# A change to a kernel

A Trainium2 kernel in Tile. Each change is traced through the code before it is run; then its result is given, and at the end why.

## The inputs

From the reference program:

~~~python
D_MODEL = 1024
BATCH = 1
SEQ = 512
DEPTH = 1
GRID_W = 64
CTX_LEN = 256
N_MOD = 6
EPS = 1e-6
RW_HEAD_DIM = 64
RW_HEADS = (D_MODEL // 2) // RW_HEAD_DIM
RW_WIDTH = RW_HEADS * RW_HEAD_DIM
RW_DECAY_LORA = 64
RW_AAA_LORA = 64
RW_GATE_LORA = 128
RW_GN_EPS = 1e-5 * RW_HEAD_DIM
CONV_K = 3
HG_KEY_DIM = 64
HG_VAL_DIM = 64
HG_HEADS = (D_MODEL // 2) // HG_VAL_DIM
HG_KWIDTH = HG_HEADS * HG_KEY_DIM
HG_VWIDTH = HG_HEADS * HG_VAL_DIM
HG_CHUNK = 32
D_MIX = RW_WIDTH + HG_VWIDTH
IN_SPLITS = (RW_WIDTH, RW_WIDTH, RW_WIDTH, 2 * RW_DECAY_LORA, 2 * RW_AAA_LORA, RW_GATE_LORA,
             HG_KWIDTH, HG_KWIDTH, HG_KWIDTH, HG_VWIDTH, HG_VWIDTH)
P_IN = sum(IN_SPLITS)
N_EXPERTS = 64
N_GROUPS = 8
TOPK_GROUPS = 4
TOP_K = 8
D_EXPERT = D_MODEL // 4
D_SHARED = D_MODEL // 4
ROUTE_SCALE = 2.5
MOE_BLOCK = 256
kernel_name = 'hybrid_rwkv7_hgrn2_moe_dit_layer'
~~~

The reference program's inputs, by name, type and shape:

~~~text
x: float32 [1, 512, 1024]
c: float32 [1, 1024]
ctx: float32 [1, 256, 1024]
c_ctx: float32 [1024]
w_mod: float32 [1, 1024, 6144]
b_mod: float32 [1, 6144]
norm1_g: float32 [1, 1024]
norm2_g: float32 [1, 1024]
w_in: float32 [1, 1024, 4480]
rw_conv: float32 [1, 3, 3, 1536]
rw_w0: float32 [1, 2, 512]
rw_w2: float32 [1, 2, 64, 512]
rw_a0: float32 [1, 2, 512]
rw_a2: float32 [1, 2, 64, 512]
rw_g2: float32 [1, 128, 512]
rw_k_k: float32 [1, 512]
rw_k_a: float32 [1, 512]
rw_r_k: float32 [1, 8, 64]
rw_lnx_g: float32 [1, 512]
rw_lnx_b: float32 [1, 512]
hg_lb_logits: float32 [2, 2, 512]
hg_norm_g: float32 [1, 64]
w_out: float32 [1, 1024, 1024]
router_w: float32 [1, 1024, 64]
router_b: float32 [1, 64]
exp_w_gate: float32 [1, 64, 1024, 256]
exp_w_up: float32 [1, 64, 1024, 256]
exp_w_down: float32 [1, 64, 256, 1024]
sh_w_gate: float32 [1, 1024, 256]
sh_w_up: float32 [1, 1024, 256]
sh_w_down: float32 [1, 256, 1024]
final_norm_g: float32 [1024]
~~~

## The kernel

This version passes the check below. Parts that the changes do not touch are left out, as marked.

~~~python
import math
from contextlib import ExitStack
import concourse.bass as bass
import concourse.tile as tile
from concourse import mybir
from concourse._compat import with_exitstack
F32 = mybir.dt.float32
FR = mybir.dt.float32r
BF = mybir.dt.bfloat16
I32 = mybir.dt.int32
U8 = mybir.dt.uint8
AF = mybir.ActivationFunctionType
OP = mybir.AluOpType
PSUM = bass.MemoryType.PSUM
D = 1024
SEQ = 512
CTX = 256
NT = SEQ + CTX
# ... lines 19 to 27 stand in the diff
@with_exitstack
def hybrid_layer(ctx, tc, x, c, xctx, c_ctx, w_mod, b_mod, norm1_g, norm2_g, w_in, rw_conv, rw_w0, rw_w2,
                 rw_a0, rw_a2, rw_g2, rw_k_k, rw_k_a, rw_r_k, rw_lnx_g, rw_lnx_b, hg_lb_logits, hg_norm_g,
                 w_out, router_w, router_b, exp_w_gate, exp_w_up, exp_w_down, sh_w_gate, sh_w_up, sh_w_down,
                 final_norm_g, out, dbg=None):
    nc = tc.nc
    act, dve, pool, pe = nc.scalar, nc.vector, nc.gpsimd, nc.tensor
    dbg = dbg or {}
    def bc(ap, shape):
        return ap.to_broadcast(shape)
    def dram2(t, off, dims):
        return bass.AP(tensor=t.tensor, offset=t.offset + off, ap=[list(d) for d in dims])
    const = ctx.enter_context(tc.tile_pool(name="const", bufs=1))
    fa = ExitStack()
    psc = [fa.enter_context(tc.tile_pool(name="psA", bufs=1, space=PSUM))]
    def psb(tag, name):
        return psc[0].tile([128, 512], F32, name=name, tag=tag, bufs=2)
# ... lines 45 to 48 left out
    jp = const.tile([128, 128], I32)
    pool.iota(jp, pattern=[[1, 128]], base=0, channel_multiplier=-1)
    ident = const.tile([128, 128], F32)
    dve.tensor_scalar(ident, jp, 0.0, None, op0=OP.is_equal)
    pidx_i = const.tile([128, 1], I32)
    pool.iota(pidx_i, pattern=[[1, 1]], base=0, channel_multiplier=1)
    pidx = const.tile([128, 1], F32)
    dve.tensor_copy(pidx, pidx_i)
    hm = const.tile([128, 2], F32)
    dve.tensor_scalar(hm[:, 0:1], pidx, 64.0, None, op0=OP.is_lt)
    dve.tensor_scalar(hm[:, 1:2], pidx, 64.0, None, op0=OP.is_ge)
# ... lines 60 to 65 left out
    dve.scalar_tensor_tensor(p64, hm[:, 1:2], -64.0, pidx, op0=OP.mult, op1=OP.add)
    col_i = const.tile([128, 64], I32)
# ... lines 68 to 76 left out
    for d in range(2):
        m = mk1
        if d == 0:
            dve.tensor_scalar(m[:, 0:64], colf, p64, None, op0=OP.is_gt)
            dve.tensor_scalar(m[:, 64:128], colf, p64, None, op0=OP.is_ge)
        else:
            for q0, pp in ((0, rp64), (64, p64)):
                s = slice(q0, q0 + 64)
                dve.tensor_scalar(m[s, 0:64], colf[s], pp[s], None, op0=OP.is_gt)
# ... lines 86 to 94 left out
    for d in range(2):
# ... lines 96 to 104 left out
        hgm.append(m)
    vr = const.tile([128, 128], F32, tag="rows")
# ... lines 107 to 124 left out
    pe.transpose(p[:, 0:128], vr, ident)
    dve.tensor_copy(vc, p[:, 0:128])
    cvr = const.tile([128, 128], F32, tag="rows")
# ... lines 128 to 133 left out
    pe.transpose(p[:, 0:128], cvr, ident)
    act.activation(cv, p[:, 0:128], AF.Copy)
# ... lines 136 to 142 left out
    for l in range(2):
        dve.tensor_tensor(lv[:, :, :, 1 + l], l3[:, :, l, :], lv[:, :, :, 0], OP.subtract)
# ... lines 145 to 161 left out
    dve.tensor_scalar(p32[:, 0:1], pidx, 32.0, None, op0=OP.is_ge)
    for q in (64.0, 96.0):
        dve.tensor_scalar(p32[:, 1:2], pidx, q, None, op0=OP.is_ge)
        dve.tensor_tensor(p32[:, 0:1], p32[:, 0:1], p32[:, 1:2], OP.add)
    dve.scalar_tensor_tensor(p32[:, 1:2], p32[:, 0:1], -32.0, pidx, op0=OP.mult, op1=OP.add)
# ... lines 167 to 171 left out
    dram = ctx.enter_context(tc.tile_pool(name="dram", bufs=1, space=bass.MemoryType.DRAM))
    def dt(name, shape):
        return dram.tile(list(shape), F32, name=name)
    WCT = {False: 64, True: 128}
    PKW = {lat: 256 + 6 * w + 128 for lat, w in WCT.items()}
    KT_d = {j: dt(f"kt{j}", (128, NT)) for j in range(4)}
    RT_d = {j: dt(f"rt{j}", (128, SEQ)) for j in range(4)}
    VT_d = {j: dt(f"vt{j}", (128, NT)) for j in range(4)}
    PK_d = {(j, lat): dt(f"pk{j}_{int(lat)}", (NCH - NCC if lat else NCC, 128, PKW[lat]))
            for j in range(4) for lat in (False, True)}
    VR_d = {j: dt(f"vr{j}", (NT, 128)) for j in range(4)}
    BN_d = {j: dt(f"bn{j}", (128, SEQ)) for j in range(4)}
    GT_d = {j: dt(f"gt{j}", (128, SEQ)) for j in range(4)}
    MR_d = dt("modrow", (1, 4 * D))
    H2_d = dt("h2", (SEQ, D))
    X1_d = dt("x1", (SEQ, D))
    ACC = dt("acc", (SEQ + 128, D))
    TB = dram.tile([64 * CAP, 4], F32, name="tb")
    fy = ExitStack()
    pers = fy.enter_context(tc.tile_pool(name="pers", bufs=1, side="right"))
    y_rw = pers.tile([128, 4, SEQ], F32)
    y_hg = pers.tile([128, 4, SEQ], F32)
    fw = ExitStack()
    rwc = fw.enter_context(tc.tile_pool(name="rwc", bufs=1, side="right"))
    PC = rwc.tile([128, 4, 2, NCH], F32)
    fh = ExitStack()
    hp = fh.enter_context(tc.tile_pool(name="hp", bufs=1))
    hTh = hp.tile([128, 8, NT], FR)
    hTl = hp.tile([128, 8, NT], FR)
    wp = fh.enter_context(tc.tile_pool(name="wp", bufs=2, reuse_waits="tile"))
    modc = const.tile([128, 16, 2], F32)
    with ExitStack() as es:
        mp = es.enter_context(tc.tile_pool(name="mp", bufs=2))
        xp = es.enter_context(tc.tile_pool(name="xp", bufs=6))
        hT = mp.tile([128, 8, NT], F32, name="hT", bufs=1)
        xts = []
        for t in range(6):
            src = xctx if t < 2 else x
            r0 = t if t < 2 else t - 2
            xt = xp.tile([128, D], F32, name="xt")
            nc.sync.dma_start(xt, dram2(src, r0 * 128 * D, [[D, 128], [1, D]]))
            xts.append(xt)
        ssx = const.tile([128, 6, 2], F32)
        for t in range(6):
            sq = xp.tile([128, D], F32, name="sq", bufs=2)
            act.activation(sq, xts[t], AF.Square, accum_out=ssx[:, t, 0:1])
# ... lines 218 to 221 left out
            for h in range(2):
                pt = prw("p_xt")
                for q in range(4):
                    kt = h * 4 + q
                    pe.transpose(pt[:, q * 128:q * 128 + 128], xts[t][:, kt * 128:kt * 128 + 128], ident)
                act.activation(hT[:, h * 4:h * 4 + 4, t * 128:t * 128 + 128],
                               pt.rearrange("p (q n) -> p q n", q=4), AF.Copy)
        pc = prw("p_modc")
        for m in range(4):
            pm = pmm("p_mod")
            for h in range(2):
                wm = mp.tile([128, 4, 512], F32, name="wm", bufs=3)
                nc.sync.dma_start(wm, dram2(w_mod, m * 512 + h * 512 * 6144, [[6144, 128], [128 * 6144, 4], [1, 512]]))
                for kt in (0, 2, 1, 3):
                    g = 2 * h + kt // 2
                    pe.matmul(pm[32 * g:32 * g + 32, :], sil[:, 4 * h + kt, :], wm[:, kt, :], start=(kt % 2 == 0),
                              stop=(kt % 2 == 1))
            mr = mp.tile([128, 512], F32, name="mr")
            act.activation(mr, pm, AF.Copy)
# ... lines 241 to 247 left out
                                 op0=OP.add, op1=OP.mult)
        for kt in range(8):
            for r, s in ((0, slice(CTX, NT)), (1, slice(0, CTX))):
                sc1, sh1 = modc[:, 8 + kt, r:r + 1], modc[:, kt, r:r + 1]
                act.activation(hTh[:, kt, s], hT[:, kt, s], AF.Identity, scale=sc1, bias=sh1)
                dve.tensor_scalar(hT[:, kt, s], hT[:, kt, s], sc1, sh1, op0=OP.mult, op1=OP.add)
            dve.tensor_tensor(hTl[:, kt], hT[:, kt], hTh[:, kt].bitcast(F32), OP.subtract)
    with tc.tile_pool(name="dfl", bufs=1, side="right", reuse_waits="tile") as dp:
        NR = 64 * CAP // 128
        ri = dp.tile([128, NR], I32)
        pool.iota(ri, pattern=[[1, NR]], base=0, channel_multiplier=NR)
        dve.tensor_scalar(ri, ri, 127, None, op0=OP.bitwise_and)
        dfl = dp.tile([128, NR, 4], F32)
        pool.memset(dfl, 0.0)
        dve.tensor_scalar(dfl[:, :, 2], ri, float(SEQ), None, op0=OP.add)
# ... lines 263 to 270 stand in the diff
    def wsplit():
        m = mseq[len(wsp)]
        w = wp.tile([128, 8, 128], F32, name="w_raw", bufs=3)
        nc.sync.dma_start(w, dram2(w_in, m * 128, [[4480, 128], [128 * 4480, 8], [1, 128]]))
        wh = wp.tile([128, 8, 128], FR, name="w_hi")
        wl = wp.tile([128, 8, 128], FR, name="w_lo")
        act.activation(wh, w, AF.Copy)
        dve.tensor_tensor(wl, w, wh.bitcast(F32), OP.subtract)
        wsp.append((m, wh, wl))
    pn_ = [0]
    def proj(m, with_ctx):
        i = pn_[0]
        pn_[0] += 1
        while len(wsp) < min(i + 2, len(mseq)):
            wsplit()
        assert wsp[i][0] == m
        _, wh, wl = wsp[i]
        out_ = []
        for nm, s in (("p_lat", slice(CTX, NT)), ("p_ctx", slice(0, CTX)))[:1 + with_ctx]:
            p = pmm(nm)
            for kt in range(8):
                o = p[:, 0:s.stop - s.start]
                pe.matmul(o, wh[:, kt, :], hTh[:, kt, s], start=(kt == 0), stop=False)
                pe.matmul(o, wl[:, kt, :], hTh[:, kt, s], start=False, stop=False)
                pe.matmul(o, wh[:, kt, :], hTl[:, kt, s], start=False, stop=(kt == 7))
            out_.append(o)
        return out_ if with_ctx else (out_[0], None)
    def evac(dst, pl, pc_, func=AF.Copy):
        act.activation(dst[:, CTX:], pl, func)
        if pc_ is not None:
            act.activation(dst[:, 0:CTX], pc_, func)
# ... lines 302 to 313 left out
    def tok_major(src, dst, alloc):
        for g0, g1 in ((0, 4), (4, 6)):
            pt = alloc("p_tok")
            for g in range(g0, g1):
                pe.transpose(pt[:, (g - g0) * 128:(g - g0) * 128 + 128], src[:, g * 128:g * 128 + 128], ident)
            act.activation(dst[:, g0:g1].rearrange("p g v -> p (g v)"), pt[:, 0:(g1 - g0) * 128], AF.Copy)
    def hgrn_pair(j):
        NG6 = NT // 128
        hq = hqs[j % 2]
        qg = hq.tile([128, 2, SEQ], F32, name="qg")
        for i, m, sc_ in ((0, 15 + j, 0.125), (1, 31 + j, 1.0)):
            pl, _ = proj(m, False)
            act.activation(qg[:, i], pl, AF.Sigmoid)
            dve.scalar_tensor_tensor(qg[:, i], pl, sc_, qg[:, i], op0=OP.mult, op1=OP.mult)
        qs, gs = qg[:, 0], qg[:, 1]
        Vt = hq.tile([128, NG6, 128], F32, name="Vt")
        pl, pcx = proj(27 + j, True)
        iT = hq.tile([128, NT], F32, name="iT")
        evac(iT, pl, pcx)
# ... lines 333 to 335 left out
        for d in range(2):
            ck = hq.tile([128, 2, NT], F32, name="ck")
            pl, pcx = proj(19 + 4 * d + j, True)
# ... lines 339 to 341 left out
            for s_, pp_ in ((slice(CTX, NT), pl), (slice(0, CTX), pcx)):
                act.activation(sp[:, s_], pp_, AF.Sigmoid)
                act.activation(ck[:, 1, s_], pp_, AF.Sigmoid, scale=-1.0)
            act.activation(sp, sp, AF.Ln, scale=olb, bias=lbc)
# ... lines 346 to 355 left out
            dve.tensor_tensor(e1, cl, bc(cum[:, 8:24, mid:mid + 1], [128, 16, 32]), OP.subtract)
            k0 = hq.tile([128, 16, 32], F32, name="k0")
            act.activation(k0, e1, AF.Exp, scale=-1.0)
# ... lines 359 to 367 left out
            dve.tensor_tensor(ke, bc(cum[:, :, end:end + 1], [128, 24, 32]), cum, OP.subtract)
# ... lines 369 to 372 left out
            pre = hq.tile([128, NG6, 4], F32, name="pre")
            suf = hq.tile([128, NG6, 4], F32, name="suf")
            Dg = hq.tile([128, NG6], F32, name="Dg")
            pool.memset(pre[:, :, o4[0]:o4[0] + 1], 1.0)
            pool.memset(suf[:, :, o4[3]:o4[3] + 1], 1.0)
            for a in range(3):
                u, v_ = o4[a], o4[a + 1]
                dve.tensor_tensor(pre[:, :, v_], pre[:, :, u], D4[:, :, u], OP.mult)
# ... lines 381 to 384 left out
            dve.tensor_tensor(q3, qe, bc(pre[:, 2:].rearrange("p g n -> p (g n)")[:, :, None], [128, 16, 32]), OP.mult)
# ... lines 386 to 401 left out
            kr_ = slice(32 * ksec, 32 * ksec + 64)
            e1_ = e1.rearrange("p a b -> p (a b)")
            for g in (0, 2):
                for h in range(2):
                    r = slice(64 * h, 64 * h + 64)
# ... lines 407 to 409 left out
                    p2 = pa[:, 384:512].rearrange("p (g i) -> p g i", g=2)
                    for i in range(2):
                        gs_ = slice((g + i) * 128, (g + i) * 128 + 128)
# ... lines 413 to 415 left out
                        pe.matmul(p2[kr_, i], k2[r, g + i].rearrange("p n b -> p (n b)"),
# ... lines 417 to 419 left out
                    for n in range(2):
                        r0 = 64 * n + 32 * (1 - odd)
                        c0 = 64 * n + 32 * odd
                        act.activation(Pv[r0:r0 + 32, :, c0:c0 + 32], p1[r0:r0 + 32, :, n, :], AF.Copy)
                    c0 = 32 * qsec
                    act.activation(Pv[kr_, :, c0:c0 + 64], p2[kr_], AF.Copy)
# ... lines 426 to 428 left out
            order = [0, 1, 2, 3, 4, 5] if d == 0 else [1, 0, 5, 4, 3, 2]
            st = hq.tile([128, NG6, 128], F32, name="hst")
            pool.memset(st, 0.0)
            for i, g in enumerate(order[:5]):
                pkv = psb('c', "p_kv")
                pe.matmul(pkv[:, 0:128], k3t[:, g, :], Vt[:, g, :], start=True, stop=True)
                nx = order[i + 1]
                for h in range(2):
                    r = slice(64 * h, 64 * h + 64)
# ... lines 438 to 443 left out
            po = psb('c', "p_o")
            for g in range(4):
                s = slice(g * 128, g * 128 + 128)
                pe.matmul(po[:, s], st[:, 2 + g, :], q3[:, s], start=True, stop=False)
                for h in range(2):
                    r = slice(64 * h, 64 * h + 64)
                    pe.matmul(po[r, s], Vt[:, 2 + g, r], Pg[:, g, h, :], start=False, stop=True)
            if d == 0:
                act.activation(y, po, AF.Copy)
            else:
                dve.tensor_tensor(y, y, po, OP.add)
        osq = hq.tile([128, SEQ], F32, name="osq", tag="e1")
        act.activation(osq, y, AF.Square)
# ... lines 457 to 469 left out
    hqs = [fq.enter_context(tc.tile_pool(name="hqa", bufs=1, side="right", reuse_waits="tile"))]
    fv = ExitStack()
    cvp = fv.enter_context(tc.tile_pool(name="cvp", bufs=2, side="right", reuse_waits="tile"))
# ... lines 473 to 490 left out
    def conv(m, dst, with_ctx):
        pl, pcx = proj(m, with_ctx)
        rw_, rc_ = raws[rawn[0] % 2]
        rawn[0] += 1
        k_ = lambda tap: cv[:, tap * 12 + m:tap * 12 + m + 1]
# ... lines 496 to 502 left out
        act.activation(dl, p3, AF.Copy, scale=k_(4))
# ... lines 504 to 519 left out
    def rw_cols(j):
        for m, t, ctx_ in ((4 + j, KT_d, True), (j, RT_d, False), (8 + j, VT_d, True)):
            dst = cvp.tile([128, NT if ctx_ else SEQ], F32, name="cdst")
# ... lines 523 to 527 left out
    st_ = [{} for _ in range(4)]
    def rw_head(j):
# ... lines 530 to 533 left out
        sq = pp.tile([128, NT], F32, name="sqk", tag="b_")
        act.activation(sq, kT, AF.Square, scale=V('kk', j))
# ... lines 536 to 558 left out
        st_[j].update(kT=kT, rT=rT, kk=kk, kds=[])
# ... lines 560 to 592 left out
        act.activation(a_, a_, AF.Identity, scale=V('ka', j), bias=omka[:, j:j + 1])
        yield
        act.activation(cs, cs, AF.Exp, scale=KAPPA)
# ... lines 596 to 602 left out
        for c0, c1 in parts:
# ... lines 604 to 610 left out
        for c0, c1 in parts:
# ... lines 612 to 619 left out
        st_[j][d] = bk, ar
        yield
    def pk(j, lat, f0, f1, rows=slice(0, 128)):
# ... lines 623 to 625 left out
        return bass.AP(tensor=t.tensor, offset=t.offset + rows.start * W + f0,
                       ap=[[W, rows.stop - rows.start], [128 * W, n], [1, f1 - f0]])
    def blk(t, d, q):
        return bass.AP(tensor=t.tensor, offset=t.offset + (d * 2 + q) * NCH * 2 * 1024,
                       ap=[[32, 32], [1024, 2 * NCH], [1, 32]])
    def rw_scores(j, d):
        bk, ar = st_[j][d]
        SA = st_[j]["SA"]
# ... lines 634 to 660 left out
        for n in range(0, NCH, 4):
            pt = psb("s", "p_kb")
# ... lines 663 to 683 left out
    def rw_systems(j):
        SA = st_[j]["SA"]
# ... lines 686 to 710 left out
    def rw_merge(j):
# ... lines 712 to 717 left out
        NH = NCH // 2
# ... lines 719 to 721 left out
        for n0 in (0, NH):
            n1 = n0 + NH
            p1 = psb("s", "p_m1")
            p2 = psb("s", "p_m2")
            nk = NH * 64
# ... lines 727 to 747 left out
    pl, pcx = proj(12, True)
    evac(twd, pl, pcx, AF.Tanh)
    pl, pcx = proj(13, True)
    evac(adt, pl, pcx)
    pl, _ = proj(14, False)
    act.activation(sgd, pl, AF.Sigmoid)
    for j in range(4):
        pg = prw("p_gate")
# ... lines 756 to 759 left out
    def rw_chain(j):
# ... lines 761 to 764 left out
        for n0, n1 in ((0, NCC), (NCC, NCH)):
            for d in range(2):
                c0 = step_chunk(n0, d)
                ap = bass.AP(tensor=v.tensor, offset=v.offset + c0 * 8192, ap=[[128, 64], [8192 - 16384 * d, n1 - n0], [1, 128]])
                ldq.dma_start(Wv[64 - 64 * d:128 - 64 * d, n0:n1, d, :], ap)
        for n in range(NCH):
            cns = [step_chunk(n, d) for d in range(2)]
            lat = n >= NCC
            last = n == NCH - 1
# ... lines 774 to 784 left out
            for d in range(2):
                r = slice(64 * d, 64 * d + 64)
                rv = slice(64 - 64 * d, 128 - 64 * d)
# ... lines 788 to 795 left out
            act.activation(Rs, pR[:, 0:128], AF.Copy)
            pU = psb(tg, "p_u")
            for d in range(2):
                r = slice(64 * d, 64 * d + 64)
# ... lines 800 to 802 left out
                if d == 0:
                    act.activation(W[r, d, :], pU[r, 0:128], AF.Copy)
# ... lines 805 to 807 left out
            if not last:
# ... lines 809 to 814 left out
                for h in range(2):
                    o = slice(64 * h, 64 * h + 64)
# ... lines 817 to 821 left out
            if lat:
# ... lines 823 to 829 left out
                for d in range(2):
                    t0 = (cns[d] - NCC) * 64
                    yv = y_rw[:, j, t0:t0 + 64]
                    if n < NCC + 4:
                        act.activation(yv, pY[:, d * 64:d * 64 + 64], AF.Copy)
# ... lines 835 to 837 left out
            if not last:
                S = Sn
        bon = cp.tile([128, SEQ], F32, name="bon", bufs=1)
# ... lines 841 to 844 left out
        dve.tensor_tensor(y, y, pm, OP.subtract)
        sq = cp.tile([128, SEQ], F32, name="gsq", tag="gte", bufs=1)
        act.activation(sq, y, AF.Square)
        pq = psb(tg, "p_var")
        pe.matmul(pq, bones64, sq, start=True, stop=True)
        dve.tensor_scalar(sq, pq, GN_EPS, None, op0=OP.add)
        act.activation(sq, sq, AF.Sqrt)
        dve.reciprocal(sq, sq)
        dve.tensor_tensor(y, y, sq, OP.mult)
        dve.tensor_scalar(y, y, V('lg', j), V('lb', j), op0=OP.mult, op1=OP.add)
        gt = cp.tile([128, SEQ], F32, name="gte", tag="gte", bufs=1)
# ... lines 856 to 858 left out
    def mod_rows():
        for m in range(4, 12):
            pm = psb("h", "p_mod2")
            for half in range(2):
# ... lines 863 to 865 left out
                for kt in (0, 2, 1, 3):
                    g = 2 * half + kt // 2
                    pe.matmul(pm[32 * g:32 * g + 32, :], sil[:, 4 * half + kt, :], wm[:, kt, :],
                              start=(kt % 2 == 0), stop=(kt % 2 == 1))
            mr = mo.tile([128, 512], F32, name="mr2")
            act.activation(mr, pm, AF.Copy)
# ... lines 872 to 876 left out
            nc.sync.dma_start(MR_d[:, (m - 4) * 512:(m - 3) * 512], br)
            yield
    def out_hg():
        wo = mo.tile([128, 4, D], F32, name="wo1")
        nc.sync.dma_start(wo, dram2(w_out, 512 * D, [[D, 128], [128 * D, 4], [1, D]]))
        g1r = mo.tile([128, D], F32, name="g1r")
        nc.sync.dma_start(g1r, dram2(MR_d, 0, [[0, 128], [1, D]]))
        for t in range(4):
            ts = slice(t * 128, t * 128 + 128)
            xt = mo.tile([128, D], F32, name="xt1", bufs=2)
            nc.sync.dma_start(xt, dram2(x, t * 128 * D, [[D, 128], [1, D]]))
            tp = mo.tile([128, D], F32, name="tp1", bufs=2)
            for n in range(2):
                yield
                po = prw("p_out1")
                for kt in range(4):
                    pe.matmul(po, y_hg[:, kt, ts], wo[:, kt, n * 512:n * 512 + 512], start=(kt == 0), stop=(kt == 3))
                cs_ = slice(n * 512, n * 512 + 512)
                dve.tensor_tensor(tp[:, cs_], po, g1r[:, cs_], OP.mult)
            pool.tensor_tensor(tp, tp, xt, OP.add)
            nc.sync.dma_start(X1_d[ts, :], tp)
    def drain(*gs):
        for g in gs:
            for _ in g:
                pass
    def weave(*gs):
        live = [[iter(g), n] for g, n in gs]
        while live:
            for it in list(live):
                for _ in range(it[1]):
                    if next(it[0], live) is live:
# ... lines 908 to 918 left out
    hqs.append(fq.enter_context(tc.tile_pool(name="hqb", bufs=1, side="right", reuse_waits="tile")))
# ... lines 920 to 923 left out
    pp = fr.enter_context(tc.tile_pool(name="pp", bufs=1, reuse_waits="tile"))
    xa = fr.enter_context(tc.tile_pool(name="xa", bufs=1, reuse_waits="tile"))
    fq.close()
    fz = ExitStack()
    cp = fz.enter_context(tc.tile_pool(name="cp", bufs=2, side="right", reuse_waits="tile"))
    xq = fz.enter_context(tc.tile_pool(name="xq", bufs=1, side="right", reuse_waits="tile"))
# ... lines 930 to 934 left out
    def sa():
        for j in range(4):
            yield from rw_head(j)
            while j >= 2 and not merged[j - 2]:
                yield
            st_[j]["SA"] = xq.tile([128, NCH, 2, 64], F32, name="SA", bufs=2)
            yield from chained(rw_oper(j, 0), rw_scores(j, 0), rw_oper(j, 1), rw_scores(j, 1))
            st_[j]["sc"] = True
    def sb():
        for j in range(4):
            while "sc" not in st_[j]:
# ... lines 946 to 949 left out
    def run():
        nonlocal mo
        m, b, fill, act_, nx = sa(), sb(), None, [], 0
        while True:
            if m and next(m, m) is m:
                m = None
            if b and next(b, b) is b:
                b = None
                fr.close()
                mo = fz.enter_context(tc.tile_pool(name="mo", bufs=1, reuse_waits="tile"))
                fill = chained(mod_rows(), out_hg())
            if fill and next(fill, fill) is fill:
                fill = None
            if len(act_) < 2 and nx < 4 and merged[nx]:
                act_.append(rw_chain(nx))
                nx += 1
            for c in list(act_):
                for _ in range(1 if m else 2):
                    if next(c, c) is c:
                        act_.remove(c)
                        break
            if not (m or b or fill or act_) and nx == 4:
                return
    mo = None
    run()
    fz.close()
    fw.close()
    fa.close()
    if dbg.get('yrw') is not None:
        nc.sync.dma_start(dbg['yrw'], y_rw)
# ... lines 980 to 991 stand in the diff
    ls = fs.enter_context(tc.tile_pool(name="ls", bufs=1, side="right", reuse_waits="tile"))
# ... lines 993 to 998 stand in the diff
    nc.sync.dma_start(wo, dram2(w_out, 0, [[D, 128], [128 * D, 4], [1, D]]))
# ... lines 1000 to 1006 stand in the diff
    bcast_row(n2r, norm2_g, 0, D)
    dve.scalar_tensor_tensor(s2r, s2r, 1.0, n2r, op0=OP.add, op1=OP.mult)
    rw_t = lc.tile([128, 8, 64], F32)
    nc.sync.dma_start(rw_t, dram2(router_w, 0, [[512, 128], [64, 8], [1, 64]]))
    rb_t = lc.tile([128, 64], F32)
    bcast_row(rb_t, router_b, 0, 64)
    shgu = ls.tile([128, 2, 2048], F32)
    nc.sync.dma_start(shgu[:, 0], dram2(sh_w_gate, 0, [[2048, 128], [1, 2048]]))
# ... lines 1015 to 1022 stand in the diff
    tri_i = lc.tile([128, 8, 8], I32)
    pool.iota(tri_i, pattern=[[1, 8], [-1, 8]], base=0, channel_multiplier=0)
    dve.tensor_scalar(trig, tri_i, 0.0, None, op0=OP.is_gt)
    tris = lc.tile([128, 128], BF)
    dve.tensor_scalar(tris, jp, 0.0, None, op0=OP.is_gt)
# ... lines 1028 to 1034 stand in the diff
    scat = []
    def pst(tag, n, name):
        return psc[0].tile([128, 512], F32, name=name, tag=tag, bufs=n)
    def ffn_in(halves, pl):
        pg = pst("gu", 2, "p_gu")
        for kt in range(8):
            for r, lhs, w in halves:
                pe.matmul(pg[r], lhs(kt), w[0][:, :, kt * 256:kt * 256 + 256], start=(kt == 0), stop=(kt == 7))
        return pg
    def ffn_out(pg, halves, pl):
        sl = pl.tile([128, 256], F32, name="sl", bufs=2)
        act.activation(sl, pg[:, 0:256], AF.Silu)
        av = pl.tile([128, 2, 128], F32, name="av", bufs=2)
        dve.tensor_tensor(av.rearrange("s t p -> s p t"), sl.rearrange("s (p t) -> s p t", t=2),
                          pg[:, 256:512].rearrange("s (p t) -> s p t", t=2), OP.mult)
        pt = pst("at", 1, "p_at")
        for t in range(2):
            pe.transpose(pt[:, t * 128:t * 128 + 128], av[:, t, :], ident)
        at = pl.tile([128, 256], F32, name="at", bufs=2)
        act.activation(at, pt[:, 0:256], AF.Copy)
        py = [pst("py", 3, "p_y0"), pst("py", 3, "p_y1")]
        for n in range(2):
            for t in range(2):
                for r, lhs, w in halves:
                    pe.matmul(py[n][r], at[:, t * 128 + r.start:t * 128 + r.stop],
                              w[1][:, t * 1024 + n * 512:t * 1024 + n * 512 + 512], start=(t == 0), stop=(t == 1))
        return py
    for t in range(4):
# ... lines 1063 to 1082 stand in the diff
        nc.sync.dma_start(H2_d[ts, :], h2.rearrange("s k p -> s (k p)"))
        for h in range(2):
            pt = pst("pt", 2, "p_h2")
            for q in range(4):
                pe.transpose(pt[:, q * 128:q * 128 + 128], h2[:, h * 4 + q, :], ident)
            act.activation(h2T[:, h * 4:h * 4 + 4, ts], pt.rearrange("p (q n) -> p q n", q=4), AF.Copy)
        pr = pst("at", 1, "p_rt")
        for kt in range(8):
            pe.matmul(pr[:, 0:64], h2T[:, kt, ts], rw_t[:, kt, :], start=(kt == 0), stop=(kt == 7))
        sc = lw.tile([128, 64], F32, name="sc")
        act.activation(sc, pr[:, 0:64], AF.Sigmoid)
        sv = lw.tile([128, 64], F32, name="sv")
        dve.tensor_tensor(sv, sc, rb_t, OP.add)
        m8 = lw.tile([128, 8, 8], F32, name="m8")
        for g in range(8):
            dve.max(m8[:, g, :], sv[:, g * 8:g * 8 + 8])
        gs = lw.tile([128, 8], F32, name="gs")
        dve.tensor_tensor(gs, m8[:, :, 0], m8[:, :, 1], OP.add)
        c1 = lw.tile([128, 8, 8], F32, name="c1")
        c2 = lw.tile([128, 8, 8], F32, name="c2")
        ga, gb = bc(gs[:, None, :], [128, 8, 8]), bc(gs[:, :, None], [128, 8, 8])
        dve.tensor_tensor(c1, ga, gb, OP.is_gt)
# ... lines 1105 to 1107 left out
        gm = lw.tile([128, 2, 8], F32, name="gm")
        dve.tensor_reduce(gm[:, 1], c1, mybir.AxisListType.X, OP.add)
        dve.tensor_scalar(gm[:, 0], gm[:, 1], 3.5, None, op0=OP.is_lt)
        dve.tensor_scalar(gm[:, 1], gm[:, 0], 1e30, -1e30, op0=OP.mult, op1=OP.add)
        sm = lw.tile([128, 64], F32, name="sm")
# ... lines 1113 to 1115 left out
        t8 = lw.tile([128, 8], F32, name="t8")
        dve.max(t8, sm)
        ix = lw.tile([128, 8], mybir.dt.uint32, name="ix")
        dve.max_index(ix, t8, sm)
        ef = lw.tile([128, 8], F32, name="ef")
        dve.tensor_copy(ef, ix)
        mr_ = lw.tile([128, 64], F32, name="mrep")
        dve.match_replace(mr_, t8, sm, -2e30)
        dve.tensor_tensor(Ms[:, t, :], mr_, sm, OP.not_equal)
        pp_ = pst("at", 1, "p_pos")
# ... lines 1126 to 1128 left out
        pos = lw.tile([128, 64], F32, name="pos")
        dve.tensor_copy(pos, pp_[:, 0:64])
        gj = lw.tile([128, 8], F32, name="gj")
        pj_ = lw.tile([128, 8], F32, name="pj_")
        scr = lw.tile([128, 64], F32, name="scr")
        for k in range(8):
            dve.scalar_tensor_tensor(scr, iota64, ef[:, k:k + 1], pos, op0=OP.is_equal, op1=OP.mult,
                                     accum_out=pj_[:, k:k + 1])
        dve.scalar_tensor_tensor(pj_, ef, float(CAP), pj_, op0=OP.mult, op1=OP.add)
        ti = lw.tile([128, 8], I32, name="ti", bufs=4)
        dve.tensor_copy(ti, pj_)
        for k in range(8):
            dve.scalar_tensor_tensor(scr, iota64, ef[:, k:k + 1], sc, op0=OP.is_equal, op1=OP.mult,
                                     accum_out=gj[:, k:k + 1])
        gsum = lw.tile([128, 1], F32, name="gsum")
        dve.tensor_reduce(gsum, gj, mybir.AxisListType.X, OP.add)
        te = lw.tile([128, 8, 4], F32, name="te", bufs=4)
        dve.tensor_copy(te, bc(tokf[:, t:t + 1][:, :, None], [128, 8, 4]))
        dve.reciprocal(gsum, gsum)
        dve.tensor_scalar(te[:, :, 1], gj, gsum, 2.5, op0=OP.mult, op1=OP.mult)
        for k in range(8):
            st = pool.indirect_dma_start(out=TB, out_offset=bass.IndirectOffsetOnAxis(ap=ti[:, k:k + 1], axis=0),
                                         in_=te[:, k, :], in_offset=None)
            for o in scat:
                tc.declare_no_dep(st.ins, o.ins, reason="rows of the list are distinct")
            scat.append(st)
    LT2 = ls.tile([64, 256, 4], F32)
    nc.sync.dma_start(LT2.rearrange("e s f -> e (s f)"), TB.rearrange("(e s) f -> e (s f)", s=CAP)[:, 0:1024])
    pcn = pst("py", 3, "p_cnt")
    for u in range(4):
        pe.matmul(pcn[:, 0:64], ones, Ms[:, u, :], start=(u == 0), stop=(u == 3))
    for u in range(4):
        pe.matmul(pcn[0:64, 64:65], Ms[:, u, :], ones[:, 0:1], start=(u == 0), stop=(u == 3))
# ... lines 1162 to 1170 stand in the diff
    dve.tensor_reduce(rankc, G, mybir.AxisListType.X, OP.add)
    GT = ls.tile([64, 64], BF)
    dve.tensor_scalar(GT, keyr[0:64], keyc, None, op0=OP.is_lt)
    P = ls.tile([64, 64], F32)
    dve.tensor_scalar(P, iota64[0:64], rankc, None, op0=OP.is_equal)
    prk = pst("py", 3, "p_rank")
    pe.matmul(prk[0:1, 0:64], pidx[0:64], P, start=True, stop=True)
    dve.tensor_copy(esr, prk[0:1, 0:64])
    pcap = pst("py", 3, "p_cap")
# ... lines 1180 to 1189 stand in the diff
    dve.tensor_tensor(cntr, cntr, cap, OP.subtract)
    for q in range(4):
        dve.tensor_scalar(fl[:, q], cntr, 128.0 * q + 0.5, None, op0=OP.is_gt)
        dve.tensor_copy(vl[:, 0, q], iota64)
        dve.scalar_tensor_tensor(vl[:, 1, q], iota64, float(CAP), cap, op0=OP.mult, op1=OP.add)
        if q:
            dve.tensor_scalar(vl[:, 1, q], vl[:, 1, q], 128.0 * q, None, op0=OP.add)
    flf = fl.rearrange("p q e -> p (q e)")
    onesf = ls.tile([128, 256], F32)
    dve.memset(onesf, 1.0)
    dve.tensor_tensor_scan(cu, onesf, flf, 0.0, OP.mult, OP.add)
    dve.tensor_tensor(cu, cu, flf, OP.subtract)
    L2 = ls.tile([128, 3], F32)
    s256 = ls.tile([128, 256], F32)
    for i in range(2):
        vf = vl[:, i].rearrange("p q e -> p (q e)")
        dve.tensor_tensor(vf, vf, flf, OP.mult)
        dve.scalar_tensor_tensor(s256, cu, pidx, vf, op0=OP.is_equal, op1=OP.mult, accum_out=L2[:, i:i + 1])
    dve.tensor_reduce(L2[:, 2:3], flf, mybir.AxisListType.X, OP.add)
    px_ = pst("py", 3, "p_l2")
    pe.transpose(px_[0:3, 0:128], L2, ident)
    L2t = ls.tile([3, 128], I32)
    dve.tensor_copy(L2t, px_[0:3, 0:128])
# ... lines 1213 to 1311 stand in the diff
        o = nc.sync.value_load(xrow[0:1, bass.ds(i + 64, 1)], min_val=0, max_val=63 * CAP + SEQ)
        lx = mw.tile([128, 4], F32, name="lx", bufs=1)
# ... lines 1314 to 1320 stand in the diff
    with tc.For_i(0, nx) as i:
# ... lines 1322 to 1336 stand in the diff
        dve.tensor_scalar(ss[:, 0:1], ss[:, 0:1], 1.0 / D, EPS, op0=OP.mult, op1=OP.add)
        act.activation(ss[:, 1:2], ss[:, 0:1], AF.Sqrt)
        dve.reciprocal(ss[:, 1:2], ss[:, 1:2])
        dve.scalar_tensor_tensor(at, at, ss[:, 1:2], fr, op0=OP.mult, op1=OP.mult)
        nc.sync.dma_start(of[ts, :], at)
    fd.close()
_INS = ['x', 'c', 'ctx', 'c_ctx', 'w_mod', 'b_mod', 'norm1_g', 'norm2_g', 'w_in', 'rw_conv', 'rw_w0', 'rw_w2',
        'rw_a0', 'rw_a2', 'rw_g2', 'rw_k_k', 'rw_k_a', 'rw_r_k', 'rw_lnx_g', 'rw_lnx_b', 'hg_lb_logits',
        'hg_norm_g', 'w_out', 'router_w', 'router_b', 'exp_w_gate', 'exp_w_up', 'exp_w_down', 'sh_w_gate',
        'sh_w_up', 'sh_w_down', 'final_norm_g']
def kernel(**inputs):
    import numpy as np
    import concourse.bacc as bacc
    from concourse.bass_utils import run_bass_kernel_spmd
    nc = bacc.Bacc("TRN2", target_bir_lowering=False, num_devices=1)
    arrays, args = {}, []
    for name in _INS:
        a = np.ascontiguousarray(inputs[name])
        arrays[f"in_{name}_dram"] = a
        args.append(nc.dram_tensor(f"in_{name}_dram", a.shape, mybir.dt.from_np(a.dtype), kind="ExternalInput").ap())
    args.append(nc.dram_tensor("out_0_dram", (1, SEQ, D), F32, kind="ExternalOutput").ap())
# ... lines 1358 to 1361 left out
~~~

## The check

Each version is built for the chip and then run in the instruction-level simulator with its race detector on. The run must end, and the outputs must be finite and agree with the reference within bounds. A version can fail by a data race, a semaphore race, a deadlock, NaN or inf, wrong values, a read of memory that it has not written, or a refusal by the build. The simulator fills memory that was never written with NaN and refuses most reads of bytes that still belong to an earlier tile. Tile gives a tile its slot at its first write; tiles of one tag take their slots in the order in which the code first writes them, while other ready work may be reordered; a deadlock over slots is found when the kernel is built. The race detector takes semaphore waits and drains, with what follows from them, as order. Queue order serves between TensorE's matmuls and transposes, except in the row-tile case below; on another engine it does not order a compute instruction's write after an earlier compute instruction's read, whatever the distance. It also counts as data races, when nothing orders them, two engines on one PSUM bank and 32-partition quadrant, reads included; two matmuls from different row tiles of one tiling mode into one bank and quadrant; and two Pool instructions in which different Q7 cores both read or both write the same 16 partitions, the cores being counted from each operand's start partition. A wait on an engine's compute instruction covers its earlier compute instructions. Most reads of SBUF or PSUM bytes last written under another tensor's name are refused, padding included.

## Change 1, to the kernel above

~~~diff
--- before.py
+++ after.py
@@ -19,9 +19,9 @@
 NCH = NT // 64
 NCC = CTX // 64
 CAP = 640
-LAG = 4
-NWL, NWR = 2, 3
-NBIG, NONE = 6, 32
+NW = 5
+NP = 2
+NONE, NTWO, NFOUR = 32, 22, 8
 KAPPA = math.exp(-0.5)
 EPS = 1e-6
 GN_EPS = 64e-5
@@ -263,8 +263,7 @@
         nc.sync.dma_start(TB.rearrange("(p r) f -> p (r f)", p=128), dfl.rearrange("p r f -> p (r f)"))
         zt = dp.tile([128, D], F32)
         pool.memset(zt, 0.0)
-        for q in range(5):
-            nc.sync.dma_start(ACC[q * 128:(q + 1) * 128, :], zt)
+        nc.sync.dma_start(ACC[SEQ:SEQ + 128, :], zt)
     mseq = [12, 13, 14] + [m for j in range(4) for m in (4 + j, j, 8 + j)]
     mseq += [m for j in range(4) for m in (15 + j, 31 + j, 27 + j, 19 + j, 23 + j)]
     wsp = []
@@ -980,12 +979,18 @@
         nc.sync.dma_start(dbg['yhg'], y_hg)
     psc[0] = ctx.enter_context(tc.tile_pool(name="psC", bufs=1, space=PSUM, reuse_waits="tile"))
     late = ctx.enter_context(tc.tile_pool(name="late", bufs=1, reuse_waits="tile"))
-    x1 = late.tile([128, 4, D], F32)
-    NTWO = (64 - NONE) // 2
-    NBLK = NONE + NBIG + NTWO
+    B2, BP = NONE, NONE + 3
+    BF_ = BP + NTWO // 2
+    BS = BF_ + NFOUR // 4
+    NBLK = BS + NP
+    NSUB = 2 + NTWO // 2
     LI = late.tile([128, NBLK, 2], I32)
-    LI2 = late.tile([64, NTWO], I32)
+    LI2 = late.tile([64, NSUB + 3 * (NFOUR // 4)], I32)
     LG = late.tile([128, NBLK], F32)
+    identr = late.tile([128, 128], FR)
+    dve.tensor_copy(identr, ident)
+    g2r = late.tile([128, D], F32)
+    wl = late
     esr = late.tile([1, 64], I32)
     xrow = late.tile([1, 192], I32)
     fs = ExitStack()
@@ -993,6 +998,13 @@
     fc = ExitStack()
     lc = fc.enter_context(tc.tile_pool(name="lc", bufs=1, reuse_waits="tile"))
     lw = fc.enter_context(tc.tile_pool(name="lw", bufs=2, reuse_waits="tile"))
+    def load(er, pl):
+        wgu = pl.tile([128, 2, 2048], F32, name="wgu")
+        wd = pl.tile([128, 2048], F32, name="wd")
+        for dst, src in ((wgu[:, 0], exp_w_gate), (wgu[:, 1], exp_w_up), (wd, exp_w_down)):
+            v = src.rearrange("o e a b -> (o e) (a b)")
+            i = nc.sync.dma_start(dst, v[bass.ds(er, 1), :].rearrange("o (p f) -> (o p) f", p=128))
+        return wgu, wd, i.ins
     def bcast_row(dst, t, off, n):
         nc.sync.dma_start(dst, dram2(t, off, [[0, 128], [1, n]]))
     wo = lc.tile([128, 4, D], F32)
@@ -1000,7 +1012,7 @@
     g1r = lc.tile([128, D], F32)
     s2r = lc.tile([128, D], F32)
     sh2r = lc.tile([128, D], F32)
-    n2r = lc.tile([128, D], F32)
+    n2r = lw.tile([128, D], F32, name="n2r", tag="sq2", bufs=2)
     bcast_row(g1r, MR_d, 0, D)
     bcast_row(sh2r, MR_d, D, D)
     bcast_row(s2r, MR_d, 2 * D, D)
@@ -1015,8 +1027,8 @@
     nc.sync.dma_start(shgu[:, 1], dram2(sh_w_up, 0, [[2048, 128], [1, 2048]]))
     shd = ls.tile([128, 2048], F32)
     nc.sync.dma_start(shd, dram2(sh_w_down, 0, [[2048, 128], [1, 2048]]))
-    g2r = ls.tile([128, D], F32)
     bcast_row(g2r, MR_d, 3 * D, D)
+    sload = [load(i, wl) for i in range(NP)]
     h2T = ls.tile([128, 8, SEQ], F32)
     iota64 = colf
     trig = lc.tile([128, 8, 8], F32)
@@ -1028,7 +1040,9 @@
     ones = ls.tile([128, 128], BF)
     dve.memset(ones, 1.0)
     Ms = ls.tile([128, 4, 64], BF)
-    tokid = lc.tile([128, 4], I32)
+    tokid = late.tile([128, 4], I32)
+    ones32 = late.tile([128, 1], F32)
+    dve.memset(ones32, 1.0)
     pool.iota(tokid, pattern=[[128, 4]], base=0, channel_multiplier=1)
     tokf = lc.tile([128, 4], F32)
     dve.tensor_copy(tokf, tokid)
@@ -1063,20 +1077,22 @@
         ts = slice(t * 128, t * 128 + 128)
         xt = lw.tile([128, D], F32, name="xt2")
         nc.sync.dma_start(xt, X1_d[ts, :])
+        x1 = lw.tile([128, D], F32, name="sq2", bufs=2)
         for n in range(2):
             po = pst("gu", 2, "p_out")
             for kt in range(4):
                 pe.matmul(po, y_rw[:, kt, ts], wo[:, kt, n * 512:n * 512 + 512], start=(kt == 0), stop=(kt == 3))
             cs_ = slice(n * 512, n * 512 + 512)
-            dve.tensor_tensor(x1[:, t, cs_], po, g1r[:, cs_], OP.mult)
-            dve.tensor_tensor(x1[:, t, cs_], x1[:, t, cs_], xt[:, cs_], OP.add)
+            dve.tensor_tensor(x1[:, cs_], po, g1r[:, cs_], OP.mult)
+            dve.tensor_tensor(xt[:, cs_], x1[:, cs_], xt[:, cs_], OP.add)
         sq = lw.tile([128, D], F32, name="sq2", bufs=2)
+        nc.sync.dma_start(ACC[ts, :], xt)
         ss = lw.tile([128, 2], F32, name="ss2")
-        act.activation(sq, x1[:, t], AF.Square, accum_out=ss[:, 0:1])
+        act.activation(sq, xt, AF.Square, accum_out=ss[:, 0:1])
         dve.tensor_scalar(ss[:, 0:1], ss[:, 0:1], 1.0 / D, EPS, op0=OP.mult, op1=OP.add)
         act.activation(ss[:, 1:2], ss[:, 0:1], AF.Sqrt)
         dve.reciprocal(ss[:, 1:2], ss[:, 1:2])
-        dve.scalar_tensor_tensor(sq, x1[:, t], ss[:, 1:2], s2r, op0=OP.mult, op1=OP.mult)
+        dve.scalar_tensor_tensor(sq, xt, ss[:, 1:2], s2r, op0=OP.mult, op1=OP.mult)
         h2 = lw.tile([128, 8, 128], F32, name="h2")
         dve.tensor_tensor(h2.rearrange("s k p -> s p k"), sq.rearrange("s (p k) -> s p k", k=8),
                           sh2r.rearrange("s (p k) -> s p k", k=8), OP.add)
@@ -1162,9 +1178,17 @@
     cntr = ls.tile([128, 64], F32)
     dve.tensor_copy(cntr, pcn[:, 0:64])
     keyr = ls.tile([128, 64], F32)
-    dve.scalar_tensor_tensor(keyr, cntr, 64.0, iota64, op0=OP.mult, op1=OP.subtract)
+    pre = ls.tile([128, 4, 64], F32)
+    pcol = ls.tile([64, 2], F32)
+    for m, k_, v in ((pre[:, 0], pre[:, 1], iota64), (pcol[:, 0:1], pcol[:, 1:2], pidx[0:64])):
+        dve.tensor_scalar(m, v, NP - 0.5, None, op0=OP.is_gt)
+        dve.tensor_scalar(k_, m, -1e6, 1e6, op0=OP.mult, op1=OP.add)
+        dve.tensor_tensor(k_, k_, v, OP.add)
+    dve.tensor_tensor(keyr, cntr, pre[:, 0], OP.mult)
+    dve.scalar_tensor_tensor(keyr, keyr, 64.0, pre[:, 1], op0=OP.mult, op1=OP.subtract)
     keyc = ls.tile([64, 1], F32)
-    dve.scalar_tensor_tensor(keyc, pcn[0:64, 64:65], 64.0, pidx[0:64], op0=OP.mult, op1=OP.subtract)
+    dve.tensor_tensor(keyc, pcn[0:64, 64:65], pcol[:, 0:1], OP.mult)
+    dve.scalar_tensor_tensor(keyc, keyc, 64.0, pcol[:, 1:2], op0=OP.mult, op1=OP.subtract)
     G = ls.tile([64, 64], BF)
     rankc = ls.tile([64, 1], F32)
     dve.tensor_scalar(G, keyr[0:64], keyc, None, op0=OP.is_gt)
@@ -1180,10 +1204,11 @@
     pe.matmul(pcap[:, 0:64], ones[0:64], GT, start=True, stop=True)
     cap = ls.tile([128, 64], F32)
     cap2 = ls.tile([128, 64], F32)
-    dve.tensor_scalar(cap, pcap[:, 0:64], NBIG - 0.5, 128.0, op0=OP.is_lt, op1=OP.mult)
-    dve.tensor_scalar(cap2, pcap[:, 0:64], NONE - 0.5, 64.0, op0=OP.is_lt, op1=OP.mult)
-    dve.tensor_tensor(cap, cap, cap2, OP.add)
-    dve.tensor_scalar(cap, cap, 64.0, None, op0=OP.add)
+    dve.tensor_scalar(cap, pcap[:, 0:64], 63.5 - NP, 96.0, op0=OP.is_gt, op1=OP.mult)
+    for r, c_ in ((1, 64.0), (5, 64.0), (NONE, 64.0), (NONE + NTWO, 32.0)):
+        dve.tensor_scalar(cap2, pcap[:, 0:64], r - 0.5, c_, op0=OP.is_lt, op1=OP.mult)
+        dve.tensor_tensor(cap, cap, cap2, OP.add)
+    dve.tensor_scalar(cap, cap, 32.0, None, op0=OP.add)
     fl = ls.tile([128, 4, 64], F32)
     vl = ls.tile([128, 2, 4, 64], F32)
     cu = ls.tile([128, 256], F32)
@@ -1213,99 +1238,106 @@
     for i in range(3):
         nc.sync.dma_start(xrow[0:1, i * 64:i * 64 + 64], L2t[i:i + 1, 0:64])
     pl_ = pst("at", 1, "p_slots")
-    plv = pl_[:, 0:192].rearrange("p (f b) -> p f b", f=3)
+    plv = pl_[:, 0:3 * NBLK].rearrange("p (f b) -> p f b", f=3)
+    sub = pl_[:, 3 * NBLK:3 * NBLK + NSUB + 3 * (NFOUR // 4)]
+    def slots(f, b, nb, s0, n, r0, step=1, i=0):
+        ex = P[:, r0:r0 + step * (nb - 1) + 1:step]
+        pe.matmul(plv[n * i:n * i + n, f, b:b + nb], LT2[:, s0:s0 + n, f], ex, start=True, stop=True)
+        if i and f == 2:
+            c0 = b - B2 - 1 if n == 64 else NSUB + (i - 1) * (NFOUR // 4)
+            pe.matmul(sub[0:n, c0:c0 + nb], LT2[:, s0:s0 + n, f], ex, start=True, stop=True)
     for f in range(3):
-        pe.matmul(plv[:, f, 0:NONE], LT2[:, 0:128, f], P[:, 0:NONE], start=True, stop=True)
-        pe.matmul(plv[:, f, NONE:NONE + NBIG], LT2[:, 128:256, f], P[:, 0:NBIG], start=True, stop=True)
-        for h in range(2):
-            pe.matmul(plv[64 * h:64 * h + 64, f, NONE + NBIG:NBLK], LT2[:, 0:64, f], P[:, NONE + h::2],
-                      start=True, stop=True)
-    pe.matmul(pl_[0:64, 192:192 + NTWO], LT2[:, 0:64, 2], P[:, NONE + 1::2], start=True, stop=True)
+        slots(f, 0, NONE, 0, 128, 0)
+        slots(f, B2, 1, 128, 128, 0)
+        for i in range(2):
+            slots(f, B2 + 1, 2, 128, 64, 1 + i, 2, i)
+            slots(f, BP, NTWO // 2, 0, 64, NONE + i, 2, i)
+        for i in range(4):
+            slots(f, BF_, NFOUR // 4, 0, 32, NONE + NTWO + i, 4, i)
+        slots(f, BS, NP, 0, 128, 64 - NP)
     dve.tensor_copy(LI[:, :, 0], plv[:, 0, 0:NBLK])
     dve.tensor_copy(LI[:, :, 1], plv[:, 2, 0:NBLK])
-    dve.tensor_copy(LI2, pl_[0:64, 192:192 + NTWO])
+    dve.tensor_copy(LI2[:, 0:NSUB], sub[0:64, 0:NSUB])
+    dve.tensor_copy(LI2[0:32, NSUB:], sub[0:32, NSUB:])
     act.activation(LG, plv[:, 1, 0:NBLK], AF.Copy)
     fc.close()
+    def add_rows(py, g, rows, pl, yo_bufs):
+        yo = pl.tile([128, D], F32, name="yo", bufs=yo_bufs)
+        for n in range(2):
+            cs_ = slice(n * 512, n * 512 + 512)
+            dve.scalar_tensor_tensor(yo[:, cs_], py[n], g, g2r[:, cs_], op0=OP.mult, op1=OP.mult)
+        for r, ix in rows:
+            pool.indirect_dma_start(out=ACC, out_offset=bass.IndirectOffsetOnAxis(ap=ix, axis=0),
+                                    in_=yo[r], in_offset=None, compute_op=OP.add)
     full = slice(0, 128)
     for t in range(4):
         hv = [(full, (lambda kt, t=t: h2T[:, kt, t * 128:t * 128 + 128]), (shgu, shd))]
         pg = ffn_in(hv, ls)
-        py = ffn_out(pg, hv, ls)
-        st_ = ls.tile([128, D], F32, name="sht", bufs=1)
-        for n in range(2):
-            cs_ = slice(n * 512, n * 512 + 512)
-            dve.tensor_tensor(st_[:, cs_], py[n], g2r[:, cs_], OP.mult)
-        pool.tensor_tensor(x1[:, t], x1[:, t], st_, OP.add)
+        add_rows(ffn_out(pg, hv, ls), ones32, [(full, tokid[:, t:t + 1])], ls, 1)
     fs.close()
     fy.close()
     fd = ExitStack()
     mw = fd.enter_context(tc.tile_pool(name="mw", bufs=2, reuse_waits="tile"))
-    wl = fd.enter_context(tc.tile_pool(name="wl", bufs=NWL, reuse_waits="tile"))
-    wr = fd.enter_context(tc.tile_pool(name="wr", bufs=NWR, side="right", reuse_waits="tile"))
-    nload = [0]
+    wr = fd.enter_context(tc.tile_pool(name="wr", bufs=NW - NP, side="right", reuse_waits="tile"))
+    nload = [NP]
     last = []
     def expert(r):
         with tc.issue_after(last[-1]) if last else ExitStack():
             return nc.sync.value_load(esr[0:1, r:r + 1], min_val=0, max_val=63)
-    def load(er):
-        pl = wl if nload[0] % (NWL + NWR) < NWL else wr
+    def weights(r):
+        if r >= 64 - NP:
+            return sload[r - 64 + NP][0:2]
+        pl = wl if nload[0] % NW < NP else wr
         nload[0] += 1
-        wgu = pl.tile([128, 2, 2048], F32, name="wgu")
-        wd = pl.tile([128, 2048], F32, name="wd")
-        for dst, src in ((wgu[:, 0], exp_w_gate), (wgu[:, 1], exp_w_up), (wd, exp_w_down)):
-            v = src.rearrange("o e a b -> (o e) (a b)")
-            i = nc.sync.dma_start(dst, v[bass.ds(er, 1), :].rearrange("o (p f) -> (o p) f", p=128))
-        last.append(i.ins)
-        return wgu, wd
+        *w, i = load(expert(r), pl)
+        last.append(i)
+        return w
     def front(tok):
-        xg = mw.tile([128, D], F32, name="xg", bufs=4)
-        pool.indirect_dma_start(out=xg, out_offset=None, in_=H2_d,
+        xg = mw.tile([128, D], FR, name="xg", bufs=4)
+        pool.indirect_dma_start(out=xg.bitcast(F32), out_offset=None, in_=H2_d,
                                 in_offset=bass.IndirectOffsetOnAxis(ap=tok, axis=0))
         xT = mw.tile([128, 8, 128], F32, name="xT")
         for h in range(2):
-            pt = pst("pt", 2, "p_xg")
+            pt = psc[0].tile([128, 512], FR, name="p_xg", tag="pt", bufs=2)
             for q in range(4):
                 kt = h * 4 + q
-                pe.transpose(pt[:, q * 128:q * 128 + 128], xg[:, kt * 128:kt * 128 + 128], ident)
-            act.activation(xT[:, h * 4:h * 4 + 4].rearrange("p k n -> p (k n)"), pt, AF.Copy)
+                pe.transpose(pt[:, q * 128:q * 128 + 128], xg[:, kt * 128:kt * 128 + 128], identr)
+            act.activation(xT[:, h * 4:h * 4 + 4].rearrange("p k n -> p (k n)"), pt.bitcast(F32), AF.Copy)
         return xT
     def back(pg, halves, g, rows):
-        py = ffn_out(pg, halves, mw)
-        yo = mw.tile([128, D], F32, name="yo", bufs=3)
-        act.activation(yo[:, 0:512], py[0], AF.Copy, scale=g)
-        dve.tensor_scalar(yo[:, 512:1024], py[1], g, None, op0=OP.mult)
-        for (r, _, _), ix in zip(halves, rows):
-            pool.indirect_dma_start(out=ACC, out_offset=bass.IndirectOffsetOnAxis(ap=ix, axis=0),
-                                    in_=yo[r], in_offset=None, compute_op=OP.add)
+        add_rows(ffn_out(pg, halves, mw), g, [(h[0], ix) for h, ix in zip(halves, rows)], mw, 3)
     def halves_of(xT, ws):
         n = 128 // len(ws)
         return [(slice(n * i, n * i + n), (lambda kt, i=i: xT[:, kt, n * i:n * i + n]), w) for i, w in enumerate(ws)]
-    order = []
-    kinds = {0: [('big', r) for r in range(NBIG)], 1: [('one', r) for r in range(NBIG, NONE)],
-             2: [('two', r) for r in range(NONE, 64, 2)]}
-    nk = [len(kinds[k]) for k in range(3)]
-    for i in range(sum(nk)):
-        k = max((k for k in range(3) if kinds[k]), key=lambda k: len(kinds[k]) / nk[k])
-        order.append(kinds[k].pop(0))
-    blocks = []
-    for kind, r in order:
-        if kind == 'two':
-            blocks.append(([r, r + 1], NONE + NBIG + (r - NONE) // 2))
-        else:
-            blocks.append(([r], r))
-            if kind == 'big':
-                blocks.append((None, NONE + r))
+    kinds = [[[([r], BS + r - 64 + NP)] for r in range(64 - NP, 64)],
+             [[([0], 0), ([0], B2)]] + [[([r], r), ([r + 1], r + 1), ([r, r + 1], B2 + 1 + r // 2)] for r in (1, 3)],
+             [[([r], r)] for r in range(5, NONE)],
+             [[([NONE + 2 * i, NONE + 2 * i + 1], BP + i)] for i in range(NTWO // 2)],
+             [[([NONE + NTWO + 4 * i + q for q in range(4)], BF_ + i)] for i in range(NFOUR // 4)]]
+    order = kinds[0]
+    kinds = [list(k) for k in kinds[1:]]
+    nk = [len(k) for k in kinds]
+    while any(kinds):
+        order.append(max((k for k in zip(kinds, nk) if k[0]), key=lambda k: len(k[0]) / k[1])[0].pop(0))
     pend = None
-    for rs_, b in blocks:
-        if rs_:
-            ws = [load(expert(r)) for r in rs_]
-        hv = halves_of(front(LI[:, b, 0:1]), ws)
-        pg = ffn_in(hv, mw)
-        if pend:
-            back(*pend)
-        p2 = b - NONE - NBIG
-        rows = [LI[:, b, 1:2]] if p2 < 0 else [LI[0:64, b, 1:2], LI2[:, p2:p2 + 1]]
-        pend = (pg, hv, LG[:, b:b + 1], rows)
+    for group in order:
+        held = {}
+        for rs_, b in group:
+            for r in rs_:
+                if r not in held:
+                    held[r] = weights(r)
+            hv = halves_of(front(LI[:, b, 0:1]), [held[r] for r in rs_])
+            pg = ffn_in(hv, mw)
+            if pend:
+                back(*pend)
+            n = 128 // len(rs_)
+            rows = [LI[0:n, b, 1:2]]
+            if len(rs_) == 2:
+                rows.append(LI2[0:n, b - B2 - 1:b - B2])
+            for i in range(len(rs_) - 1 if n == 32 else 0):
+                c0 = NSUB + i * (NFOUR // 4) + b - BF_
+                rows.append(LI2[0:n, c0:c0 + 1])
+            pend = (pg, hv, LG[:, b:b + 1], rows)
     back(*pend)
     def extra(i):
         er = nc.sync.value_load(xrow[0:1, bass.ds(i, 1)], min_val=0, max_val=63)
@@ -1314,7 +1346,7 @@
         nc.sync.dma_start(lx, bass.AP(tensor=TB.tensor, offset=TB.offset + o * 4, ap=[[4, 128], [1, 4]]))
         li = mw.tile([128, 4], I32, name="li", bufs=1)
         dve.tensor_copy(li, lx)
-        ws = [load(er)]
+        ws = [load(er, wr)[0:2]]
         hv = halves_of(front(li[:, 0:1]), ws)
         back(ffn_in(hv, mw), hv, lx[:, 1:2], [li[:, 2:3]])
     nx = nc.values_load(xrow[0:1, 128:129], min_val=0, max_val=64)
@@ -1322,15 +1354,11 @@
         extra(i)
     fr = mw.tile([128, D], F32, name="fr", tag="yo", bufs=3)
     bcast_row(fr, final_norm_g, 0, D)
-    g2f = mw.tile([128, D], F32, name="g2f", tag="yo", bufs=3)
-    bcast_row(g2f, MR_d, 3 * D, D)
     of = out.rearrange("b s d -> (b s) d")
     for t in range(4):
         ts = slice(t * 128, t * 128 + 128)
         at = mw.tile([128, D], F32, name="acct", tag="xg", bufs=4)
         nc.sync.dma_start(at, ACC[ts, :])
-        dve.tensor_tensor(at, at, g2f, OP.mult)
-        dve.tensor_tensor(at, at, x1[:, t], OP.add)
         sq = mw.tile([128, D], F32, name="sq3", tag="xT")
         ss = mw.tile([128, 2], F32, name="ss3")
         act.activation(sq, at, AF.Square, accum_out=ss[:, 0:1])
~~~

### Trace

1. The diff in order.
 - Constants: `NW = 5`, `NP = 2`, `NONE, NTWO, NFOUR = 32, 22, 8`.
 - ACC: only rows 512..639 are zeroed.
 - `late`: `x1` goes; `identr`, `g2r`, `tokid`, `ones32` arrive, `LI2` is widened, and `wl = late`.
 - `load` moves up and takes its pool; `sload` loads experts 0 and 1 into `wl`; `n2r` and `x1` share tag `sq2` in `lw`.
 - Token loop: `ACC[ts]` is written from `xt`.
 - Keys: experts 0 and 1 are pushed to the last ranks; new caps.
 - Slot matmuls: bank `p_slots`, column tiles of 128, 64 and 32.
 - `add_rows` with `g2r`; main loop with groups of one, two and four experts; `front` in FR; the tail drops `g2f` and `x1`.

2. Slot geometry. B2=32, BP=35, BF_=35+11=46, BS=46+2=48, NBLK=50, NSUB=2+11=13. `plv` takes columns 0..149 and `sub` takes 150..168, within 512. Pairs use ranks 32..53, since 32+1+20=53. Fours use 54+3+4=61 as the highest. The last two are 62 and 63. `sub` columns: c0=0 for B2+1 (2 wide), c0=2 for BP (11 wide), and 13, 15, 17 for the fours. LI2 is 19 wide. Reads: `b - B2 - 1` gives 2 at b=35, and `NSUB + i*2 + b - BF_` gives 13..18. Rows 32..63 of the last six LI2 columns are unwritten, but only `LI2[0:32]` is read there. All agree.

3. Keys and caps. For v>1.5 the offset is v; for experts 0 and 1 it is 1e6+v, exact in fp32. Their keys are -1000000 and -1000001, against at least -63 for the others, so rank 62 is expert 0 and rank 63 is expert 1, matching `sload[r - 64 + NP]`. Caps: rank 0 gives 32+64+64+64+32=256, ranks 1..4 give 192, 5..31 give 128, 32..53 give 64, 54..61 give 32, and 62..63 give 96+32=128. Each equals the slots that the blocks cover.

4. Does ACC hold the right base? `nc.sync.dma_start(ACC[ts, :], xt)` writes rows 0..511 with x1 and the pad rows are zeroed. Every contribution is now multiplied by `g2r` before the add. The tail reads ACC alone, which gives the old sum. `ones32` and `tokid` are written before the shared adds, and `scalar_tensor_tensor` has one PSUM tensor input. The accumulating DMAs touch the same tensor, so Tile orders them. Closed.

5. Tag `sq2` in `lw`, 2 slots: n2r, x1(0), sq(0), x1(1)... n2r dies at the `s2r` product; x1 dies at the adds into `xt`. No later tile is needed to free an earlier one.

6. How many slots do the weights have? `late = ctx.enter_context(tc.tile_pool(name="late", bufs=1, reuse_waits="tile"))` and `wl = late`. `load` does `pl.tile([128, 2, 2048], F32, name="wgu")` and `pl.tile([128, 2048], F32, name="wd")` without `bufs`. The pool therefore gives each tag one slot, although `pl = wl if nload[0] % NW < NP else wr` sends two of every five loads there. `wr` has 3 slots. The total is 4 weight sets, not 5.

7. Does this stop at once in `sload`? The second wgu waits for the last read of the first, which is block 62's `ffn_in`; that needs nothing of expert 1. The second wd waits for back(62), traced after `ffn_in` of 63, which needs only wgu. These resolve, since the loads are deferred and other ready work passes.

8. The order of groups, by remaining share; nk=(3,27,11,2). nload starts at 2.
 - First trips: the rank 0 group takes load 2, a single 3, a pair 4,5, a four 6,7,8,9. Residues mod 5: 2; 3; 4,0; 1,2,3,4. Here each group has at most one load in `wl`.
 - Then singles 10,11; pair 12,13; singles 14,15; pair 16,17; singles 18,19,20; pair 21,22; single 23; at 2/3 against 18/27 the tie goes to the first list, so group r=1 takes 24,25.
 - Then single 26; pair 27,28; singles 29,30,31; pair 32,33; single 34.
 - Now the shares are 1/3, 13/27=.481, 5/11=.4545 and 1/2, so the second four is picked, with loads 35,36,37,38. Residues 0,1,2,3: 35 and 36 both go to `wl`.

9. Can the second four finish? Name its weights A(35), B(36), C(37), D(38). B's wd shares the only `wd` slot in `late` with A's wd. Its DMA must wait for A's wd to be released, which comes after the `ffn_out` matmuls of this same block. Those need `at`, from `sl` and `av`, which read `pg` over all 128 partitions. So they need the `ffn_in` matmuls of C and D, and thus the wgu of C and D.

10. Could C and D be loaded meanwhile? `expert` wraps the read of C's number in `with tc.issue_after(last[-1])`, and `last.append(i)` recorded B's last DMA: `load` returns `i.ins` of its third transfer, the one into wd. C's `value_load` is on `nc.sync`, the same engine, so it is issued only behind B's wd DMA. C's load needs that register.

11. The ring is: B.wd DMA -> release of A.wd -> `ffn_out` of the four -> `pg` rows of C -> C.wgu -> C's `value_load` -> B.wd DMA. Reordering on TensorE does not open it, because every edge is a data, slot or stated issue edge. It uses no runtime value: the group order and pool choice are Python numbers. The first four escaped because only load 6 was in `wl`, so its B was in `wr`.

12. Would an earlier item refuse the build? The FR transposes write a 4-byte FR PSUM tile from FR operands, with `identr` written by `tensor_copy`. `xg` is filled through `bitcast(F32)`, and the printed lines show no rule against this. The four-way matmuls start at partitions 0, 32, 64 and 96, legal column tiles, all with K starting at 0 in one row tile. Space falls by 16 KiB for `x1` and rises by one 24 KiB weight set plus 4 KiB for `g2r` in `late`; a total cannot be formed from the printed lines, while the weight sets go from five to four.

13. Weighing: the slot arithmetic, keys, caps and ACC base hold. The single slot of `wgu` and `wd` in `late`, with the issue edge in `expert`, closes a cycle on every schedule at loads 35..38. The build should find it before anything runs. The forecast is a deadlock, with a refusal over the FR gather or space as a small remainder.

Verdict before the run: it deadlocks (chance of passing: 5 in 100).

### Result

The version deadlocked.

~~~text
DeadlockException: Deadlock detected!
Tile wgu_10352 (needed by I-10354, InstDMACopy from kernel.py::1006) is waiting for a slot of tag 'wgu' (without tag= or offset=, a tile's tag is its name) of pool 'late' (bufs=1); all of that tag's slots are held by wgu_10338.
Tile xT_10570 (needed by I-10576, InstActivation from kernel.py::1305) is waiting for a slot of tag 'xT' (without tag= or offset=, a tile's tag is its name) of pool 'mw' (bufs=2); all of that tag's slots are held by xT_10389, xT_10474.
Tile p_xg_10640 (needed by I-10641, InstMatmult from kernel.py::1304) is waiting for a slot of tag 'pt' of pool 'psC' (bufs=2); all of that tag's slots are held by p_xg_10571, p_xg_10577.
Tile xg_10908 (needed by I-10911, InstDMACopy from kernel.py::1297) is waiting for a slot of tag 'xg' (without tag= or offset=, a tile's tag is its name) of pool 'mw' (bufs=4); all of that tag's slots are held by xg_10635, xg_10703, xg_10764, xg_10839.
If the tiles on a line above must be live at the same time, raise bufs= for their tag or give some of them another tag.
  line 1386, in kernel: with tile.TileContext(nc) as tc:
~~~

## Trying a fix

Steps 6 to 11 found it. The message's tag 'wgu' in pool 'late' (bufs=1) is the single slot; wgu_10352 waiting on wgu_10338 fits loads 36 and 35, the ring closing already at wgu rather than wd. NP slots are needed.

~~~diff
--- before.py
+++ after.py
@@ -991,5 +991,5 @@
     dve.tensor_copy(identr, ident)
     g2r = late.tile([128, D], F32)
-    wl = late
+    wl = ctx.enter_context(tc.tile_pool(name="wl", bufs=NP, reuse_waits="tile"))
     esr = late.tile([1, 64], I32)
     xrow = late.tile([1, 192], I32)
~~~

Two slots in `wl` and three in `wr` make the five sets that `NW` counts, and loads 35 to 38 then take four different slots, so B no longer waits for A. The weights of `sload` also coexist. The risk is space: one more set adds 24 KiB while `lc`, `lw`, `ls` and `pers` are live; the printed tiles reach roughly 197 KiB before `const`, close to the limit of about 208 KiB. Chance of passing: 73 in 100.

The patched version passed the check.

The run confirms that two slots per tag for the left-hand weights remove the deadlock, and that the added 24 KiB set fits, which the forecast left open. It does not confirm which loads the message's two tiles were; the patched version was not run on a chip. The patch cures the fault for the check. It gives up only that space, and it makes up the five sets that `NW` counts.

## Why change 1 failed

The rule is that tiles of one tag share its `bufs` slots, as the message states, and a tile made without `bufs` takes its pool's default. One block may hold no more of them than that. Before the change `wl` was a pool of its own with `bufs=NWL`, that is 2; `wl = late` dropped that count.

In `ffn_in` the `kt` loop is outside and `halves` inside, so the first expert's last matmul follows the second's first one in the same `pg`. If that order is kept, which is likely, the ring closes already at `wgu`.

On a chip. The build stops while the instructions are being ordered, so no program exists and nothing reaches a chip.

The trace in hindsight. The cause is right. Step 6 decided it (no `bufs` on tiles put in `late`), with step 8's recount: loads 35, 36, 37, 38 have residues 0, 1, 2, 3.

The edges of step 11's ring, which closes at "B.wd DMA -> release of A.wd", stand in the printed code, but steps 9 to 11 miss an earlier stop: they take B's `wgu` as loaded, and the message stops one tile earlier.

The ids of the message likely point into the main loop, so step 7's preloads do not stop the build; the patched version does not test that step, since it gives each preload its own slot. Its pass also clears the FR gather and the space, left open in step 12, since it keeps the one and needs one weight set more.

To carry over. When tiles move into a helper that takes its pool as an argument, check each pool's default `bufs` against the most tiles of that tag one block holds at once, running the real group order and the pool-choice modulus.
